# A change to a kernel

A Trainium2 kernel in raw Bass. Each change is traced through the code before it is run; then its result is given, and at the end why.

## The inputs

From the reference program:

~~~python
D_MODEL = 1024
BATCH = 1
SEQ = 512
DEPTH = 2
EPS = 1e-6
MLSTM_HEADS = 4
MLSTM_HEAD_DIM = 128
MLSTM_WIDTH = MLSTM_HEADS * MLSTM_HEAD_DIM
MLSTM_CHUNK = 128
CONV_GROUPS = 4
CONV_CH = D_MODEL // 2
CONV_K = 3
IN0_WIDTH = 4 * MLSTM_WIDTH + 2 * MLSTM_HEADS + 3 * CONV_CH
MIX0_WIDTH = MLSTM_WIDTH + CONV_CH
SB_HEADS = 16
SB_HEAD_DIM = D_MODEL // SB_HEADS
SB_BLOCK = 128
PEER_HEADS = 8
PEER_NKEYS = 128
PEER_EXPERTS = PEER_NKEYS * PEER_NKEYS
PEER_QDIM = 256
PEER_HALF = PEER_QDIM // 2
PEER_TOPK = 16
PEER_TOKEN_BLOCK = 128
kernel_name = "hybrid_mlstm_conv_stickbreak_peer"
_drawn_inputs = setup_inputs
def setup_inputs(seed: int = 0) -> dict:
    key = jax.random.key(seed)
    ks = iter(jax.random.split(key, 40))
    nrm = lambda shape, s: jax.random.normal(next(ks), shape, jnp.float32) * s
    gain = lambda n: 1.0 + 0.02 * jax.random.normal(next(ks), (n,), jnp.float32)
    D = D_MODEL
    inp = {}
    inp["x"] = nrm((BATCH, SEQ, D), 1.0)
    inp["c"] = nrm((BATCH, D), 1.0)
    inp["l0_ada_w"] = nrm((D, 6 * D), 0.2 * D ** -0.5)
    inp["l0_ada_b"] = nrm((6 * D,), 0.01)
    inp["l0_norm_mix"] = gain(D)
    inp["l0_w_in"] = nrm((D, IN0_WIDTH), D ** -0.5)
    inp["l0_b_igate"] = nrm((MLSTM_HEADS,), 0.5)
    inp["l0_b_fgate"] = jnp.linspace(3.0, 6.0, MLSTM_HEADS, dtype=jnp.float32) + nrm((MLSTM_HEADS,), 0.1)
    inp["l0_conv_w"] = nrm((CONV_K, CONV_CH), CONV_K ** -0.5)
    inp["l0_mlstm_norm"] = gain(MLSTM_WIDTH)
    inp["l0_w_out"] = nrm((MIX0_WIDTH, D), MIX0_WIDTH ** -0.5)
    inp["l0_norm_ffn"] = gain(D)
    inp["l0_peer_wq"] = nrm((D, PEER_HEADS * PEER_QDIM), D ** -0.5)
    inp["l0_peer_k1"] = nrm((PEER_NKEYS, PEER_HALF), PEER_HALF ** -0.5)
    inp["l0_peer_k2"] = nrm((PEER_NKEYS, PEER_HALF), PEER_HALF ** -0.5)
    inp["l0_peer_u"] = nrm((PEER_EXPERTS, D), D ** -0.5)
    inp["l0_peer_v"] = nrm((PEER_EXPERTS, D), PEER_HEADS ** -0.5)
    inp["l1_ada_w"] = nrm((D, 6 * D), 0.2 * D ** -0.5)
    inp["l1_ada_b"] = nrm((6 * D,), 0.01)
    inp["l1_norm_mix"] = gain(D)
    inp["l1_w_qkv"] = nrm((D, 3 * D), D ** -0.5)
    inp["l1_q_norm"] = gain(SB_HEAD_DIM)
    inp["l1_k_norm"] = gain(SB_HEAD_DIM)
    inp["l1_w_out"] = nrm((D, D), D ** -0.5)
    inp["l1_norm_ffn"] = gain(D)
    inp["l1_peer_wq"] = nrm((D, PEER_HEADS * PEER_QDIM), D ** -0.5)
    inp["l1_peer_k1"] = nrm((PEER_NKEYS, PEER_HALF), PEER_HALF ** -0.5)
    inp["l1_peer_k2"] = nrm((PEER_NKEYS, PEER_HALF), PEER_HALF ** -0.5)
    inp["l1_peer_u"] = nrm((PEER_EXPERTS, D), D ** -0.5)
    inp["l1_peer_v"] = nrm((PEER_EXPERTS, D), PEER_HEADS ** -0.5)
    return inp
def setup_inputs(seed=0):
    import zlib
    import numpy as np
    out = dict(_drawn_inputs(seed))
    spreads = {}
    factors = {'l0_b_igate': 43.312,
     'l0_mlstm_norm': 2.868,
     'l1_ada_b': 2.75,
     'l1_norm_mix': 3.281,
     'l1_q_norm': 6.577,
     'l1_k_norm': 6.454,
     'l1_norm_ffn': 10.156}
    for name, (base, spread) in spreads.items():
        noise = np.random.default_rng([zlib.crc32(name.encode()), seed]).standard_normal(out[name].shape)
        drawn = base * np.exp(spread * noise) if base else spread * noise
        out[name] = __import__('jax').numpy.asarray(drawn.astype(out[name].dtype))
    for name, factor in factors.items():
        out[name] = (out[name] * factor).astype(out[name].dtype)
    return out
~~~

## The kernel

This version passes the check below. Parts that the changes do not touch are left out, as marked.

~~~python
from contextlib import ExitStack
import concourse.bass as bass
from concourse import mybir
F32 = mybir.dt.float32
F32R = mybir.dt.float32r
BF16 = mybir.dt.bfloat16
U32 = mybir.dt.uint32
ALU = mybir.AluOpType
ACT = mybir.ActivationFunctionType
AX_X = mybir.AxisListType.X
ds = bass.ds
P = 128
SEQ = 512
D = 1024
DC = D // P
# ... lines 16 to 22 left out
NKEYS = 128
GROUP = 8
NGROUP = NKEYS // GROUP
V_TURNS = (NGROUP - 4) // 2
# ... lines 27 to 69 left out
ADA = 6 * DC
def evacuators():
    dense = "a" * NKEYS + "d" * NKEYS
    layer = "d" * N_OUT + "a" * N_WQ + dense
# ... lines 74 to 82 left out
SHIFT = {"n0": (0, 0), "f0": (0, 3 * DC), "n1": (1, 0), "f1": (1, 3 * DC)}
# ... lines 84 to 91 left out
def build(nc, stream, x_t, c, ada, ada_b, gains, gate_b, conv_w, mnorm, keys, qk_norm, u0, v0, u1, v1, out_t):
# ... lines 93 to 116 left out
    mod = sb("mod", [P, 2, ADA])
    adab = sb("adab", [P, 2, ADA])
    gain = sb("gain", [P, 4, DC])
    scol = sb("scol", [P, 4, DC])
    g1p = sb("g1p", [P, 4, DC])
# ... lines 122 to 127 left out
    adacol = sb("adacol", [P, 2])
# ... lines 129 to 219 left out
    part = hot[:, 0, 0].rearrange("p t e -> p (t e)")
# ... lines 221 to 248 left out
    def S(name):
        if name not in sems:
            sems[name] = ctx.enter_context(nc.semaphore(name))
        return sems[name]
# ... lines 253 to 286 left out
    def _(pool):
        def link(ins, n=[0]):
            n[0] += 1
            ins.then_inc(S("pool_link"), 1)
            pool.wait_ge(S("pool_link"), n[0])
        for dst, src in ((adab, ada_b), (gain, gains), (gateb, gate_b), (convw, conv_w), (mnormc, mnorm),
# ... lines 293 to 348 left out
    def _(act):
# ... lines 350 to 356 left out
        def link(ins, n=[0]):
            n[0] += 1
            ins.then_inc(S("act_link"), 1)
            act.wait_ge(S("act_link"), n[0])
# ... lines 361 to 367 left out
        def ada_load(n, off=0):
            wait(act, S("ada_used"), n - 1 + off)
            src = ada[ds(2 * DC + n + off, 1), :, :].rearrange("a p n -> p (a n)")
            act.dma_start(ada_w[:, n % 2, :], src).then_inc(S(f"ada{n % 2}"), 16)
# ... lines 372 to 379 left out
        ada_load(0)
        ada_load(1)
        def norm(tag):
            l, part = SHIFT[tag]
            act.wait_ge(S("norm_var"), normed(tag, "var") + 1)
            act.activation(root_mean[:], root_mean[:], ACT.Sqrt).then_inc(S("norm_std"), 1)
            for k in range(DC):
                act.wait_ge(S("norm_y"), normed(tag, "y") + k + 1)
                act.activation(h_hi[:, k, :], hw[:, k, :], ACT.Identity, bias=mod[:, l, part + k:part + k + 1]
# ... lines 389 to 421 left out
        for m in range(N_IN):
# ... lines 423 to 425 left out
            if ADA_FROM <= m < ADA_FROM + 15:
                ada_load(2 * (m - ADA_FROM) + 2)
                ada_load(2 * (m - ADA_FROM) + 3)
# ... lines 429 to 465 left out
        def peer(layer):
# ... lines 467 to 473 left out
                t = WQ[layer] + m
                high(t + LEAD)
                act.wait_ge(tile_done, t + 1)
                wait(act, S("scores"), past["scores"] + m - 1)
                act.activation(qs[:, m % 2, :], bank[t % RING][:], ACT.Copy
                               ).then_inc(emptied_sem["a"], 1)
                if m:
                    scores_out(m - 1)
            scores_out(N_WQ - 1)
            t0 = DENSE[layer]
            stored = [S(f"gel_stored{s}") for s in range(4)]
            def u_tile(n, off=0, quads=()):
                t, s = t0 + n, n % 4
                high(t + LEAD, off)
                for q in quads:
                    gates_high(q)
                act.wait_ge(tile_done, t + 1 + off)
                wait(act, stored[s], past["gel_stored"] + 16 * (n // 4) + off * 4)
                act.activation(gel[:, s, :], bank[t % RING][:, 0:DENSE_T], ACT.Gelu).then_inc(emptied_sem["a"], 1)
                act.wait_ge(emptied_sem["a"], emptied("a", t) + off)
                act.dma_start(gel_dram[layer][ds(n + off, 1)].rearrange("a p t -> p (a t)"), gel[:, s, :]
                              ).then_inc(stored[s], 16)
            for n in range(4):
                u_tile(n)
            first = 24
            with act.Fori(0, (first - 4) // 4) as i:
                for n in range(4, 8):
                    u_tile(n, i * 4)
            for n in range(first, first + 4):
                u_tile(n)
            act.wait_ge(S("gate_arg"), past["gate_arg"] + 1)
            act.activation(ex[:, 2, :, :], ex[:, 2, :, :], ACT.Exp).then_inc(S("gate_exp"), 1)
            for n in range(first + 4, U_EARLY):
                u_tile(n)
            act.wait_ge(S("ex_tp"), past["ex_tp"] + 3)
            for n in range(3):
                act.activation(exT[:, n, :], misc[n][:], ACT.Copy).then_inc(S("exT"), 1)
            def gates_high(q):
                b, o = q // BATCH_QUADS, QUAD * (q % BATCH_QUADS)
                act.wait_ge(S("g_mm"), past["g_mm"] + q + 1)
                if b >= 2 and o == 0:
                    act.wait_ge(S(f"stored{b % 2}"), past[f"stored{b % 2}"] + 16 * (b // 2))
                act.activation(stage[:, b % 2, :, o:o + QUAD], gbank[q % 2][:, :, 0].rearrange("p t e -> p e t"),
                               ACT.Copy).then_inc(S("g_hi"), 1)
            def store_batch(b):
                act.wait_ge(S("g_out"), past["g_out"] + BATCH_QUADS * (b + 1))
                act.dma_start(g_dram[layer][b].rearrange("p e t -> p (e t)"),
                              stage[:, b % 2, :, :].rearrange("p e t -> p (e t)")).then_inc(S(f"stored{b % 2}"), 16)
            def load_unit(u, off=0):
                if not isinstance(off, int) or u >= 2:
                    act.wait_ge(S("acted"), past["acted"] + UNIT * (u - 1) + off * UNIT)
                b = u % 2
                act.dma_start(gates[:, b, :, :, :], g_dram[layer].rearrange("b p e t -> p b e t")[
                    :, :, ds(u * UNIT + off * UNIT, UNIT), :]).then_inc(S(f"unit{b}"), 16)
                act.dma_start(gin[:, b, :, :], gel_dram[layer].rearrange("e p t -> p e t")[
                    :, ds(u * UNIT + off * UNIT, UNIT), :]).then_inc(S(f"unit{b}"), 16)
            def a_high(n, off=0):
                x = gin[:, n // UNIT % 2, n % UNIT, :]
                act.wait_ge(S("product"), past["product"] + n + 1 + off)
                act.activation(a_hi[:, n // GROUP % 2, n % GROUP, :], x, ACT.Copy).then_inc(S("a_hi"), 1)
            batch_at = {quad_step(BATCH_QUADS * b + BATCH_QUADS - 1) // DC + 1: b for b in range(NBATCH)}
            for n in range(U_EARLY, NKEYS):
                u_tile(n, quads=[q for q in range(QUADS) if quad_step(q) // DC == n])
                if n in batch_at:
                    store_batch(batch_at[n])
                if n == FIRST_UNIT_AT:
                    for s in range(2):
                        act.wait_ge(S(f"stored{s}"), past[f"stored{s}"] + 16 * ((NBATCH + 1 - s) // 2))
                    for s in range(4):
                        act.wait_ge(stored[s], past["gel_stored"] + 16 * (2 * GROUP // 4))
                    for u in range(2):
                        load_unit(u)
                j = n - FIRST_UNIT_AT - 1
                if 0 <= j < GROUP // UNIT:
                    if j:
                        load_unit(j + 1)
                    for m in range(UNIT * j, UNIT * j + UNIT):
# ... lines 551 to 557 stand in the diff
                    if k % UNIT == 0 and (turn or u < NKEYS // UNIT):
# ... lines 559 to 573 stand in the diff
        def root(m):
            act.wait_ge(S("qk_var"), m + 1)
            act.activation(qrs[:], qrs[:], ACT.Sqrt).then_inc(S("qk_std"), 1)
        def v_out(k):
            act.wait_ge(S("av_tp"), k + 1)
            act.activation(av[:, :, k * P:(k + 1) * P], misc[k % 2][:].rearrange("p (c n) -> p c n", c=CH),
                           ACT.Copy).then_inc(S("av_out"), 1)
# ... lines 581 to 586 stand in the diff
                act.activation(qsq[:, m % 2, :], bank[t % RING][:], ACT.Square)
                act.activation(qf[:, m % 2, :], bank[t % RING][:], ACT.Copy
                               ).then_inc(emptied_sem["a"], 1)
            else:
                if m < 2 * DC + 2:
                    act.wait_ge(S("qk_done"), m - 1)
                wait(act, S("av_tp"), m - 2 * DC - 1)
                act.activation(qf[:, m % 2, :], bank[t % RING][:], ACT.Copy
                               ).then_inc(emptied_sem["a"], 1)
            if 1 <= m <= 2 * DC:
                root(m - 1)
            if m > 2 * DC:
                v_out(m - 2 * DC - 1)
        v_out(DC - 1)
        act.preload_act_table_set("natural_log_exp_and_others")
        act.activation(negtri_r[:], negtri[:], ACT.Copy)
        act.activation(negones_r[:], ones[:], ACT.Copy, scale=-1.0).then_inc(S("neg"), 1)
        def sticks(h):
            for j in range(CH):
                act.wait_ge(S("z_abs"), CH * h + j + 1)
                zs = sp[:, h % 2, j, j * P:]
                act.activation(zs, zs, ACT.Exp, scale=-1.0).then_inc(S("z_exp"), 1)
                act.wait_ge(S("z_exp"), CH * h + j + 1)
                act.activation(zs, zs, ACT.Ln, bias=1.0).then_inc(S("z_ln"), 1)
        def stick_highs(h):
            wait(act, S("logw"), CH * h)
            for j in range(CH):
                act.wait_ge(S("sp"), CH * h + j + 1)
                act.activation(sp_hi[:, j, j * P:], sp[:, h % 2, j, j * P:], ACT.Copy
                               ).then_inc(S("sp_hi"), 1)
        def weights(h):
            for j in range(CH):
                act.wait_ge(S("logw"), CH * h + together[j])
                wait(act, S("att_out"), h)
                act.activation(att[:, j, j * P:], zq(h, j, j), ACT.Exp).then_inc(S("att"), 1)
        def mixed(h):
            o = HD * (h % 2)
            act.wait_ge(S("att_out"), h + 1)
            act.activation(h_hi[o:o + HD, h // 2, :], obank(h)[o:o + HD, :], ACT.Copy
                           ).then_inc(S("o_hi"), 1)
        sticks(0)
        stick_highs(0)
        for h in range(SB_HEADS):
            if h + 1 < SB_HEADS:
                sticks(h + 1)
            if h:
                mixed(h - 1)
            weights(h)
            if h + 1 < SB_HEADS:
                stick_highs(h + 1)
        mixed(SB_HEADS - 1)
        projected_out(1)
        peer(1)
        for m in range(DC):
            act.wait_ge(emptied_sem["d"], emptied("d", N_TILES - 1) - DC + m + 1)
            act.dma_start(out_t[:, m, :], xT[:, m, :]).then_inc(S("out_stored"), 16)
    @block.tensor
    def _(pe):
        def tile(t, hi, lo, off=0, ready=None, width=SEQ, more=None):
            b = bank[t % RING]
            pe.wait_ge(split_lo, t + 1 + off)
            if t >= RING:
                k = EVAC[t - RING]
                pe.wait_ge(emptied_sem[k], emptied(k, t - RING) + off)
            for k in range(DC):
                if ready:
                    ready(k)
                wh = w_hi[:, t % RING, k * P:(k + 1) * P]
                wl = w_lo[:, t % RING, k * P:(k + 1) * P]
                out = b[:, 0:width]
                pe.matmul(out, wh, hi(k), start=(k == 0), stop=False)
                pe.matmul(out, wh, lo(k), start=False, stop=False)
                mm = pe.matmul(out, wl, hi(k), start=False, stop=(k == DC - 1))
            if more:
                mm = more(b)
            mm.then_inc(tile_done, 1)
        def h_tile(t, **kw):
# ... lines 664 to 806 left out
        def peer(layer):
# ... lines 808 to 880 left out
            def v_tiles(g, i=0, turn=0):
                pe.wait_ge(S("acted"), past["acted"] + GROUP * (g + 1) + (i * 16 if turn else 0))
                last = not turn and g == NGROUP - 1
                if last:
                    pe.wait_ge(S("added"), past["added"] + PICKS)
                for k in range(GROUP):
                    tile(t0 + NKEYS + g * GROUP + k, lambda b: a_hi[:, g % 2, b, :],
                         lambda b: a_lo[:, g % 2, b, :], off=i * 16 if turn else 0, width=DENSE_T,
                         more=add_fetched(k) if last else None)
            v_tiles(0)
            with pe.Fori(0, V_TURNS) as i:
                for half in range(2):
                    v_tiles(1 + half, i, 1)
            for g in range(1 + 2 * V_TURNS, NGROUP):
                v_tiles(g)
# ... lines 896 to 900 left out
            pe.matmul(misc[2 + m % 2][:], halfones[:], qsq[:, m % 2, :], start=True, stop=True
                      ).then_inc(S("qk_ss"), 1)
        def turn_v(k):
            pe.wait_ge(emptied_sem["a"], emptied("a", QKV1 + 2 * DC + k))
            wait(pe, S("av_out"), k - 1)
            for j in range(CH):
                last = pe.transpose(misc[k % 2][:, j * P:(j + 1) * P], qf[:, k % 2, j * P:(j + 1) * P],
                                    ident[:])
            last.then_inc(S("av_tp"), 1)
        for m in range(N_QKV):
            if m == 0:
                first_tiles("n1", QKV1)
            elif m >= 2:
                h_tile(QKV1 + m)
            if 1 <= m <= 2 * DC:
                square_sums(m - 1)
            if m > 2 * DC:
                turn_v(m - 2 * DC - 1)
        turn_v(DC - 1)
        pe.wait_ge(S("neg"), 1)
        pe.wait_ge(S("qk_done"), 2 * DC)
        pe.wait_ge(S("av_out"), DC)
        def logits(h):
            o, m = HD * (h % 2), h // 2
            for j in range(CH):
                if 2 <= h and j < 3:
                    pe.wait_ge(S("att"), CH * (h - 2) + together[j])
                pe.matmul(zq(h, j, j), ak[o:o + HD, m, j * P:(j + 1) * P], aq[o:o + HD, m, j * P:],
                          start=(j < 3), stop=False, skip_group_check=True)
                last = pe.matmul(zq(h, j, j)[:, 0:P], identb[:], masked[:], start=False, stop=True,
                                 skip_group_check=True)
                if j != 2:
                    last.then_inc(S("z"), 2 if j == 3 else 1)
        def log_weights(h):
            pe.wait_ge(S("sp_hi"), CH * (h + 1))
            pe.wait_ge(S("sp_lo"), CH * (h + 1))
            for j in range(CH):
                for part_ in (sp_hi, sp_lo):
                    last = pe.matmul(zq(h, j, j), negtri_r[:], part_[:, j, j * P:], start=False, stop=True,
                                     skip_group_check=True)
                    for n in range(j + 1, CH):
                        last = pe.matmul(zq(h, j, n), negones_r[:], part_[:, n, n * P:], start=False,
                                         stop=True, skip_group_check=True)
                if j != 2:
                    last.then_inc(S("logw"), 2 if j == 3 else 1)
        def weighted(h):
            o = HD * (h % 2)
            if h >= 2:
                pe.wait_ge(S("o_hi"), h - 1)
                pe.wait_ge(S("o_lo"), h - 1)
            for j in range(CH):
                pe.wait_ge(S("att"), CH * h + j + 1)
                last = pe.matmul(obank(h)[o:o + HD, j * P:], av[:, j, h * HD:(h + 1) * HD],
                                 att[:, j, j * P:], start=(j == 0), stop=(j == CH - 1), skip_group_check=True)
            last.then_inc(S("att_out"), 1)
        logits(0)
        for h in range(SB_HEADS):
            if h + 1 < SB_HEADS:
                logits(h + 1)
            if h:
                weighted(h - 1)
            log_weights(h)
        weighted(SB_HEADS - 1)
        pe.wait_ge(S("o_lo"), SB_HEADS)
        for m in range(N_OUT):
            h_tile(OUT1 + m)
        peer(1)
    @block.vector
    def _(dve):
        links = [0]
        def link(ins):
            links[0] += 1
            ins.then_inc(S("dve_link"), 1)
            dve.wait_ge(S("dve_link"), links[0])
        def ada_dot(n, dst, off=0):
            s = n % 2
            dve.wait_ge(S(f"ada{s}"), 16 * (n // 2 + 1) + (off * 8))
# ... lines 978 to 984 stand in the diff
            if k == 0:
                dve.tensor_copy(acc[:], sq[:, 0, :]).then_inc(S("norm_acc"), 1)
            else:
                dve.wait_ge(S("norm_acc"), normed(tag, "acc") + k)
                dve.tensor_tensor(acc[:], acc[:], sq[:, k % 2, :], ALU.add).then_inc(S("norm_acc"), 1)
        def root(tag):
            dve.wait_ge(S("norm_sum"), normed(tag, "sum") + 1)
            dve.tensor_scalar(root_mean[:], misc[0][:, 0:CH], EPS, None, ALU.add).then_inc(S("norm_var"), 1)
            dve.wait_ge(S("norm_std"), normed(tag, "std") + 1)
            link(dve.reciprocal(root_mean[:], root_mean[:]))
            wide = [P, CH, P]
            spread = (ident[:].unsqueeze(1).to_broadcast(wide), root_mean[:].unsqueeze(2).to_broadcast(wide))
            dve.tensor_tensor(diag[:, 0], *spread, ALU.mult).then_inc(S("norm_diag"), 1)
            link(dve.tensor_tensor(acc[:].rearrange("p (c t) -> p c t", c=CH), *spread, ALU.mult))
            dve.wait_ge(S("norm_diag"), normed(tag, "diag") + 1)
            dve.tensor_tensor(diag[:, 1], acc[:].rearrange("p (c t) -> p c t", c=CH), diag[:, 0].bitcast(F32),
                              ALU.subtract).then_inc(S("norm_diag"), 1)
            dve.wait_ge(S("norm_rstd"), normed(tag, "rstd") + 1)
        def norm(tag, n):
            l, part = SHIFT[tag]
            for k in range(DC):
                dve.scalar_tensor_tensor(out=hw[:, k, :], in0=xT[:, k, :], scalar=scol[:, n, k:k + 1], in1=misc[1][:],
                                         op0=ALU.mult, op1=ALU.mult).then_inc(S("norm_y"), 1)
            for k in range(DC):
                dve.wait_ge(S("norm_y"), normed(tag, "y") + k + 1)
                dve.wait_ge(S("norm_hi"), normed(tag, "hi") + k + 1)
                dve.scalar_tensor_tensor(out=h_lo[:, k, :], in0=hw[:, k, :], scalar=mod[:, l, part + k:part + k + 1],
                                         in1=h_hi[:, k, :].bitcast(F32), op0=ALU.add, op1=ALU.subtract
                                         ).then_inc(S("norm_lo"), 1)
        def x_update(t, m, n, off=0, width=SEQ):
            dve.wait_ge(tile_done, t + 1 + off)
            if emptied("d", t) > DC:
                dve.wait_ge(emptied_sem["d"], emptied("d", t) - DC + off)
            x = xT[:, m, 0:width]
            dve.scalar_tensor_tensor(out=x, in0=bank[t % RING][:, 0:width], scalar=g1p[:, n, m:m + 1],
                                     in1=x, op0=ALU.mult, op1=ALU.add
                                     ).then_inc(emptied_sem["d"], 1)
        dve.wait_ge(S("silu"), 1)
        for k in range(DC):
            add_square("n0", k)
        dve.wait_ge(S("small_landed"), 16 * 7)
        link(dve.tensor_scalar(qkn[:, 0:1], qkn[:, 0:1], float(HD) ** -0.5, None, ALU.mult))
        root("n0")
        def first_low(k):
            dve.wait_ge(S("norm_hi"), normed("n0", "hi") + k + 1)
            dve.scalar_tensor_tensor(out=h_lo[:, k, :], in0=hw[:, k, :], scalar=mod[:, 0, k:k + 1],
                                     in1=h_hi[:, k, :].bitcast(F32), op0=ALU.add, op1=ALU.subtract
                                     ).then_inc(S("norm_lo"), 1)
        for k in range(DC):
            dve.wait_ge(S(f"ada_first{k}"), 16)
            for n in range(2):
                last = dve.tensor_tensor_reduce(ada_first[:, k, n, :], ada_first[:, k, n, :], cvec[:], 1.0, 0.0,
                                                ALU.mult, ALU.add, mod[:, 0, n * DC + k:n * DC + k + 1])
            link(last)
            dve.tensor_tensor(mod[:, 0, k:k + 1], mod[:, 0, k:k + 1], adab[:, 0, k:k + 1], ALU.add)
            link(dve.tensor_tensor(mod[:, 0, DC + k:DC + k + 1], mod[:, 0, DC + k:DC + k + 1],
                                   adab[:, 0, DC + k:DC + k + 1], ALU.add))
            link(dve.scalar_tensor_tensor(out=scol[:, 0, k:k + 1], in0=mod[:, 0, DC + k:DC + k + 1], scalar=1.0,
                                          in1=gain[:, 0, k:k + 1], op0=ALU.add, op1=ALU.mult))
            dve.scalar_tensor_tensor(out=hw[:, k, :], in0=xT[:, k, :], scalar=scol[:, 0, k:k + 1], in1=misc[1][:],
                                     op0=ALU.mult, op1=ALU.mult).then_inc(S("norm_y"), 1)
            if k:
                first_low(k - 1)
        first_low(DC - 1)
        dve.wait_ge(emptied_sem["a"], 1)
        dve.tensor_scalar(li[:], li[:], gateb[:, 0:1], None, ALU.add)
        link(dve.tensor_scalar(lf[:], lf[:], gateb[:, 1:2], None, ALU.add))
        dve.tensor_scalar(t1[:].bitcast(U32), lf[:].bitcast(U32), NO_SIGN, None, ALU.bitwise_and
                          ).then_inc(S("row_abs"), 1)
        H = P // 2
        dve.memset(v_nat[:, :, P:], 1.0)
        dve.memset(scanb[:, :, :, 0:H], 0.0)
        dve.memset(scanm[:, :, :, 0:H], LOWEST)
        link(dve.memset(small[:], 0.0))
        dve.wait_ge(S("row_ln"), 1)
        link(dve.scalar_tensor_tensor(out=scanb[:, 0, :, H:], in0=lf[:], scalar=0.0, in1=t1[:],
                                      op0=ALU.min, op1=ALU.subtract))
# ... lines 1062 to 1065 left out
        scan(scanb, ALU.add)
# ... lines 1067 to 1072 left out
        for k in range(CH):
            link(dve.tensor_tensor(small[:, 1, k:k + 1], small[:, 0, k:k + 1], cm[:, k, P - 1:P], ALU.max))
            link(dve.tensor_tensor(small[:, 0, k + 1:k + 2], small[:, 1, k:k + 1], bsum[:, k, P - 1:P], ALU.add))
# ... lines 1076 to 1079 left out
        dve.tensor_tensor(emrow[:], mrow[:], bsum, ALU.add).then_inc(S("row_m"), 1)
        def first_ada(n):
            ada_dot(n, mod[:, 0, 2 * DC + n:2 * DC + n + 1])
        for n in range(4):
            first_ada(n)
# ... lines 1085 to 1087 left out
        for n in range(4, 2 * (11 - ADA_FROM)):
            first_ada(n)
# ... lines 1090 to 1098 left out
        def head_work(h, step):
# ... lines 1100 to 1115 left out
            elif step == 1:
# ... lines 1117 to 1120 left out
                for k in range(1, CH - 1):
                    src = misc[3][:, 2 * P:] if k == 1 else misc[0][:, 0:2 * P]
                    last = dve.scalar_tensor_tensor(out=state[:, k, :], in0=state[:, k - 1, :],
                                                    scalar=decay_b[:, h, k:k + 1], in1=src, op0=ALU.mult,
                                                    op1=ALU.add)
# ... lines 1126 to 1135 left out
            else:
                dve.wait_ge(S("hm"), h + 1)
                dve.wait_ge(S("hm_ss"), h + 1)
                dve.tensor_scalar(w2, misc[3][:], 1.0 / P, EPS, ALU.mult, ALU.add).then_inc(S("hm_var"), 1)
# ... lines 1140 to 1158 left out
        def convolve(k):
# ... lines 1160 to 1163 left out
            for n in (1, 2):
                link(dve.scalar_tensor_tensor(out=chT[:, k, n:], in0=ccT[:, k, 0:SEQ - n],
                                              scalar=convw[:, k, 2 - n:3 - n], in1=chT[:, k, n:],
                                              op0=ALU.mult, op1=ALU.add))
            dve.tensor_tensor(y, y, cbT[:, k, :], ALU.mult).then_inc(S("conv"), 1)
        for m in range(11, N_IN):
            if m < ADA_FROM + 16:
                for n in (2 * (m - ADA_FROM), 2 * (m - ADA_FROM) + 1):
                    first_ada(n)
# ... lines 1173 to 1180 left out
        dve.wait_ge(S("ada_used"), 4 * DC)
        link(dve.tensor_tensor(mod[:, 0, 2 * DC:], mod[:, 0, 2 * DC:], adab[:, 0, 2 * DC:], ALU.add))
        columns(1, 0, 3 * DC)
        dve.tensor_scalar(g1p[:, 0, :], mod[:, 0, 2 * DC:3 * DC], 1.0, None, ALU.add)
        link(dve.tensor_scalar(g1p[:, 1, :], mod[:, 0, 5 * DC:6 * DC], 1.0, None, ALU.add))
# ... lines 1186 to 1192 left out
        def peer(layer):
# ... lines 1194 to 1214 left out
            def choose(h):
                link(dve.tensor_tensor(
                    cand[:].rearrange("p c (a b) -> p c a b", a=TOPK),
                    v16[:, :, h, 0, :].unsqueeze(3).to_broadcast([P, CH, TOPK, TOPK]),
                    v16[:, :, h, 1, :].unsqueeze(2).to_broadcast([P, CH, TOPK, TOPK]), ALU.add))
# ... lines 1220 to 1231 left out
            for half in range(2):
                for c_ in range(CH):
# ... lines 1234 to 1238 left out
                    last = dve.tensor_reduce(ex[:, half, c_, :, :], pick[:], AX_X, ALU.add)
# ... lines 1240 to 1244 left out
            link(dve.tensor_reduce(red[:], ex[:, 2, :, :, :], AX_X, ALU.add))
# ... lines 1246 to 1251 left out
            dve.scalar_tensor_tensor(out=expert[:], in0=last_ex[0], scalar=float(NKEYS), in1=last_ex[1],
                                     op0=ALU.mult, op1=ALU.add).then_inc(S("picked"), 1)
# ... lines 1254 to 1259 left out
            dve.tensor_copy(share[0:FETCHED, :], misc[3][0:FETCHED, PICKS:2 * PICKS]).then_inc(S("picked"), 1)
            dve.wait_ge(S("picked"), past["picked"] + 3)
            dve.wait_ge(S("exT"), past["exT"] + 3)
            link(dve.tensor_copy(part, exT[:, 2, :]))
            link(dve.tensor_tensor(exT[:, 3, :], exT[:, 2, :], part.bitcast(F32), ALU.subtract))
            link(dve.tensor_copy(exT[:, 2, :], part.bitcast(F32)))
            def low(t, off=0):
                s = t % RING
                dve.wait_ge(split_hi, t + 1 + off)
                dve.tensor_tensor(w_lo[:, s, :], raw[:, s, :], w_hi[:, s, :].bitcast(F32),
                                  ALU.subtract).then_inc(split_lo, 1)
            def one_hots(q):
                tok = slice(QUAD * q, QUAD * q + QUAD)
                full = [P, 2, QUAD, NKEYS]
                if q >= 2:
                    dve.wait_ge(S("g_mm"), past["g_mm"] + q - 1)
                dve.tensor_tensor(hot[:, q % 2], iota[:].unsqueeze(1).unsqueeze(1).to_broadcast(full),
                                  exT[:, 0:2, tok].unsqueeze(3).to_broadcast(full),
                                  ALU.is_equal).then_inc(S("hot"), 1)
                dve.wait_ge(S("hot"), past["hot"] + q + 1)
                dve.tensor_tensor(plane[:, q % 2].rearrange("p t n e -> p n t e"),
                                  hot[:, q % 2, 1].bitcast(F32).unsqueeze(1).to_broadcast(full),
                                  exT[:, 2:4, tok].unsqueeze(3).to_broadcast(full),
                                  ALU.mult).then_inc(S("one"), 1)
            def gates_out(q):
                b, o = q // BATCH_QUADS, QUAD * (q % BATCH_QUADS)
                sums = stage[:, b % 2, :, o:o + QUAD]
                dve.wait_ge(S("g_hi"), past["g_hi"] + q + 1)
                dve.tensor_tensor(sums, sums, gbank[q % 2][:, :, 1].rearrange("p t e -> p e t"), ALU.add
                                  ).then_inc(S("g_out"), 1)
            one_hots(0)
            one_hots(1)
            dve.wait_ge(split_lo, DENSE[layer] + U_EARLY + LOW_AHEAD)
            q = 0
            for n in range(U_EARLY, U_GATED):
                low(DENSE[layer] + n + LOW_AHEAD)
                while q < QUADS and quad_step(q) < (n + 1) * DC:
                    if q + 2 < QUADS:
                        one_hots(q + 2)
                    gates_out(q)
                    q += 1
            def dot(j):
                if j == 0:
                    dve.wait_ge(S("h_rows"), past["h_rows"] + 1)
                row = u_rows[:, j % U_ROWS, :]
                dve.wait_ge(S(f"u_row{j % U_ROWS}"), past["u_row"] + 16 * (j // U_ROWS + 1))
                dve.tensor_tensor_reduce(row, row, gbank[0][:].rearrange("p t n e -> p (t n e)"), 1.0, 0.0, ALU.mult,
                                         ALU.add, z[:, j:j + 1]).then_inc(S("dotted"), 1)
            def add_row(j):
                if j == 0:
                    dve.wait_ge(S("z_gel"), past["z_gel"] + 1)
                    link(dve.tensor_tensor(share[:], share[:], z[:], ALU.mult))
                row = v_rows[:, j % V_ROWS, :]
                dve.wait_ge(S(f"v_row{j % V_ROWS}"), past["v_row"] + 16 * (j // V_ROWS + 1))
                if j == 0:
                    add = dve.tensor_scalar(fetched[:], row, share[:, 0:1], None, ALU.mult)
                else:
                    dve.wait_ge(S("added"), past["added"] + j)
                    add = dve.scalar_tensor_tensor(out=fetched[:], in0=row, scalar=share[:, j:j + 1], in1=fetched[:],
                                                   op0=ALU.mult, op1=ALU.add)
                add.then_inc(S("added"), 1)
            def product(n, off=0):
                u, j = n // UNIT, n % UNIT
                if j == 0:
                    dve.wait_ge(S(f"unit{u % 2}"), past["unit"] + 32 * (u // 2 + 1) + off * (16 // UNIT))
                x = gin[:, u % 2, j, :]
                dve.tensor_tensor(x.rearrange("p (b t) -> p b t", b=NBATCH),
                                  x.rearrange("p (b t) -> p b t", b=NBATCH),
                                  gates[:, u % 2, :, j, :], ALU.mult).then_inc(S("product"), 1)
            def a_low(n, off=0):
                hi, lo = a_hi[:, n // GROUP % 2, n % GROUP, :], a_lo[:, n // GROUP % 2, n % GROUP, :]
                dve.wait_ge(S("a_hi"), past["a_hi"] + n + 1 + off)
                dve.tensor_tensor(lo, gin[:, n // UNIT % 2, n % UNIT, :], hi.bitcast(F32), ALU.subtract
                                  ).then_inc(S("acted"), 1)
            def fetched_row(tile):
                if tile < PICKS:
                    dot(tile)
# ... lines 1337 to 1343 stand in the diff
                        low(DENSE[layer] + NKEYS + v + LOW_AHEAD)
                    if n < NKEYS:
                        product(n)
                    fetched_row(NKEYS - U_GATED - 1 + v)
                    if n < NKEYS:
                        a_low(n)
# ... lines 1350 to 1362 stand in the diff
                    fetched_row(n - U_GATED - 1)
                m = UNIT * (n - FIRST_UNIT_AT - 1)
                if 0 <= m < GROUP:
                    for j in range(UNIT):
                        product(m + j)
# ... lines 1368 to 1385 stand in the diff
            dve.wait_ge(S("qk_std"), m + 1)
            link(dve.reciprocal(qrs[:], qrs[:]))
            which, k = divmod(m, DC)
            dve.scalar_tensor_tensor(out=(aq, ak)[which][:, k, :], in0=qf[:, m % 2, :],
# ... lines 1390 to 1395 stand in the diff
            for j in range(CH):
                dve.wait_ge(S("z"), CH * h + together[j])
                dve.tensor_scalar(sp[:, h % 2, j, j * P:].bitcast(U32), zq(h, j, j).bitcast(U32),
                                  NO_SIGN, None, ALU.bitwise_and).then_inc(S("z_abs"), 1)
            for j in range(CH):
                dve.wait_ge(S("z_ln"), CH * h + j + 1)
                dve.scalar_tensor_tensor(out=sp[:, h % 2, j, j * P:], in0=zq(h, j, j), scalar=0.0,
                                         in1=sp[:, h % 2, j, j * P:], op0=ALU.max, op1=ALU.add
                                         ).then_inc(S("sp"), 1)
        def stick_lows(h):
            for j in range(CH):
                dve.wait_ge(S("sp_hi"), CH * h + j + 1)
                dve.tensor_tensor(sp_lo[:, j, j * P:], sp[:, h % 2, j, j * P:], sp_hi[:, j, j * P:].bitcast(F32),
                                  ALU.subtract).then_inc(S("sp_lo"), 1)
        def mixed_low(h):
            o = HD * (h % 2)
            dve.wait_ge(S("o_hi"), h + 1)
            dve.tensor_tensor(h_lo[o:o + HD, h // 2, :], obank(h)[o:o + HD, :],
                              h_hi[o:o + HD, h // 2, :].bitcast(F32), ALU.subtract).then_inc(S("o_lo"), 1)
        sticks(0)
        stick_lows(0)
        for h in range(SB_HEADS):
            if h + 1 < SB_HEADS:
                sticks(h + 1)
            if h:
                mixed_low(h - 1)
            if h + 1 < SB_HEADS:
                stick_lows(h + 1)
        mixed_low(SB_HEADS - 1)
        output(1)
        peer(1)
    ctx.close()
def kernel(**inputs):
    import numpy as np
    import concourse.bacc as bacc
    from concourse.bass_utils import run_bass_kernel_spmd as run
    a = {k: np.asarray(v) for k, v in inputs.items()}
    def tiles(w):
        return w.reshape(DC, P, -1, P).transpose(2, 1, 0, 3).reshape(-1, P, D)
    def expert_tiles(u, v):
        ut = u.reshape(P, NKEYS, DC, P).transpose(1, 3, 2, 0).reshape(NGROUP, GROUP, P, D)
        vt = v.reshape(P, NGROUP, GROUP, DC, P).transpose(1, 3, 0, 2, 4).reshape(NGROUP, DC, P, D)
        return [ut.reshape(-1, P, D), vt.reshape(-1, P, D)]
    def col(v, n=D):
        return v.reshape(n // P, P).T
    w_in = a["l0_w_in"]
    W = HEADS * P
    gate_tile = np.zeros((D, P), w_in.dtype)
    gate_tile[:, 0:HEADS] = w_in[:, 4 * W:4 * W + HEADS]
    gate_tile[:, 32:32 + HEADS] = w_in[:, 4 * W + HEADS:4 * W + 2 * HEADS]
    stream = np.concatenate(
        [tiles(gate_tile), tiles(w_in[:, 0:3 * W]), tiles(w_in[:, 4 * W + 2 * HEADS:]),
         tiles(w_in[:, 3 * W:4 * W]), tiles(a["l0_w_out"]), tiles(a["l0_peer_wq"])] + expert_tiles(a["l0_peer_u"], a["l0_peer_v"]) +
        [tiles(a["l1_w_qkv"]), tiles(a["l1_w_out"]), tiles(a["l1_peer_wq"])] +
        expert_tiles(a["l1_peer_u"], a["l1_peer_v"]))
    data = {
        "stream": stream,
        "x_t": a["x"].reshape(SEQ, DC, P).transpose(2, 1, 0),
        "c": a["c"].reshape(D),
        "ada": np.concatenate([a[f"l{l}_ada_w"].T.reshape(ADA, P, D) for l in range(2)]),
        "ada_b": np.stack([col(a[f"l{l}_ada_b"], ADA * P) for l in range(2)], 1),
        "gains": np.stack([col(a[n]) for n in ("l0_norm_mix", "l0_norm_ffn", "l1_norm_mix", "l1_norm_ffn")], 1),
        "gate_b": np.stack([a["l0_b_igate"], a["l0_b_fgate"]], 1),
        "conv_w": a["l0_conv_w"].reshape(3, HEADS, P).transpose(2, 1, 0),
        "mnorm": col(a["l0_mlstm_norm"], W),
        "keys": np.stack([np.stack([a[f"l{l}_peer_k{n}"].T for n in (1, 2)], 1) for l in range(2)], 1),
        "qk_norm": np.stack([np.concatenate([a[n], a[n]]) for n in ("l1_q_norm", "l1_k_norm")], 1),
    }
    data.update({f"{n}{l}": a[f"l{l}_peer_{n}"] for l in range(2) for n in ("u", "v")})
    data = {k: np.ascontiguousarray(v) for k, v in data.items()}
    nc = bacc.Bacc("TRN2", target_bir_lowering=False, num_devices=1)
    args = [nc.dram_tensor(k + "_dram", v.shape, F32, kind="ExternalInput").ap() for k, v in data.items()]
    out_t = nc.dram_tensor("out_dram", (P, DC, SEQ), F32, kind="ExternalOutput").ap()
    build(nc, *args, out_t)
    r = run(nc, [{k + "_dram": v for k, v in data.items()}], core_ids=[0])
    return r.results[0]["out_dram"].transpose(2, 1, 0).reshape(1, SEQ, D)
~~~

## The check

Each version is built for the chip and then run in the instruction-level simulator with its race detector on. The run must end, and the outputs must be finite and agree with the reference within bounds. A version can fail by a data race, a semaphore race, a deadlock, NaN or inf, wrong values, a read of memory that it has not written, or a refusal by the build. The simulator fills memory that was never written with NaN and refuses most reads of bytes that still belong to an earlier tile.

## Change 1, to the kernel above

~~~diff
--- before.py
+++ after.py
@@ -551,7 +551,7 @@
                         a_high(m)
             for s in range(4):
                 act.wait_ge(stored[s], past["gel_stored"] + 16 * (NKEYS // 4))
-            def v_tiles(g, first_ada, i=0, turn=0):
+            def v_tiles(g, i=0, turn=0):
                 for k in range(GROUP):
                     high(t0 + NKEYS + g * GROUP + k + LEAD, i * 16 if turn else 0)
                     u = ((g + 1) * GROUP + k) // UNIT + 1
@@ -559,15 +559,15 @@
                         load_unit(u, i * (2 * GROUP // UNIT) if turn else 0)
                     if turn or g < NGROUP - 1:
                         a_high((g + 1) * GROUP + k, i * 16 if turn else 0)
-                    if layer == 0 and k in (0, 2, 4):
-                        ada_load(first_ada + k // 2, i * 6 if turn else 0)
+                    if layer == 0 and k == 0:
+                        ada_load(4 * DC + g)
                     if layer == 0 and not turn and g == NGROUP - 1:
                         square("n1", k, (emptied_sem["d"], emptied("d", t0 + NKEYS + g * GROUP + k)))
             for g in range(NGROUP):
                 if g * GROUP == V_FETCH_AT:
                     act.wait_ge(S("dotted"), past["dotted"] + PICKS)
                     act.activation(z[:], z[:], ACT.Gelu).then_inc(S("z_gel"), 1)
-                v_tiles(g, 4 * DC + 3 * g)
+                v_tiles(g)
         projected_out(0)
         peer(0)
         norm("n1")
@@ -581,6 +581,9 @@
         for m in range(N_QKV):
             t = QKV1 + m
             high(t + LEAD)
+            if m < 2 * DC:
+                ada_load(4 * DC + NGROUP + 2 * m)
+                ada_load(4 * DC + NGROUP + 2 * m + 1)
             act.wait_ge(tile_done, t + 1)
             if m < 2 * DC:
                 wait(act, S("qk_done"), m - 1)
@@ -978,7 +981,7 @@
             dve.tensor_tensor_reduce(ada_w[:, s, :], ada_w[:, s, :], cvec[:], 1.0, 0.0, ALU.mult, ALU.add,
                                      dst).then_inc(S("ada_used"), 1)
         def columns(n, l, part):
-            dve.scalar_tensor_tensor(out=scol[:, n, :], in0=mod[:, l, part + DC:part + 2 * DC], scalar=1.0,
+            return dve.scalar_tensor_tensor(out=scol[:, n, :], in0=mod[:, l, part + DC:part + 2 * DC], scalar=1.0,
                                      in1=gain[:, n, :], op0=ALU.add, op1=ALU.mult)
         def add_square(tag, k):
             dve.wait_ge(S("norm_sq"), normed(tag, "sq") + k + 1)
@@ -1337,7 +1340,7 @@
                 add = tile - (NKEYS - U_GATED - 1) - V_FETCH_AT
                 if 0 <= add < PICKS:
                     add_row(add)
-            def v_tiles(g, first_ada):
+            def v_tiles(g):
                 for k in range(GROUP):
                     n, v = (g + 1) * GROUP + k, g * GROUP + k
                     if v + LOW_AHEAD < NKEYS:
@@ -1350,13 +1353,8 @@
                     x_update(DENSE[layer] + NKEYS + v, k, 2 * layer + 1, width=SEQ if g == NGROUP - 1 else DENSE_T)
                     if layer == 0 and g == NGROUP - 1 and k:
                         add_square("n1", k - 1)
-                    if layer == 0 and k in (1, 3, 5):
-                        n = first_ada + k // 2
-                        ada_dot(n, adacol[:, n % 2:n % 2 + 1])
-                        dve.wait_ge(S("ada_used"), n + 1)
-                        dve.tensor_copy(mod[:, 1, n - 4 * DC:n - 4 * DC + 1], adacol[:, n % 2:n % 2 + 1]
-                                        ).then_inc(S("ada_col"), 1)
-                        dve.wait_ge(S("ada_col"), n - 4 * DC + 1)
+                    if layer == 0 and k == 1:
+                        ada_dot(4 * DC + g, mod[:, 1, g:g + 1])
             for n in range(U_GATED, NKEYS):
                 low(DENSE[layer] + n + LOW_AHEAD)
                 if n > U_GATED:
@@ -1368,18 +1366,18 @@
                     for j in range(UNIT):
                         a_low(m + j)
             for g in range(NGROUP):
-                v_tiles(g, 4 * DC + 3 * g)
+                v_tiles(g)
         output(0)
         peer(0)
         add_square("n1", DC - 1)
         root("n1")
-        link(dve.tensor_tensor(mod[:, 1, :], mod[:, 1, :], adab[:, 1, :], ALU.add))
-        columns(2, 1, 0)
-        columns(3, 1, 3 * DC)
-        dve.tensor_scalar(g1p[:, 2, :], mod[:, 1, 2 * DC:3 * DC], 1.0, None, ALU.add)
-        link(dve.tensor_scalar(g1p[:, 3, :], mod[:, 1, 5 * DC:6 * DC], 1.0, None, ALU.add))
+        dve.wait_ge(S("ada_used"), 4 * DC + NGROUP)
+        link(dve.tensor_tensor(mod[:, 1, 0:2 * DC], mod[:, 1, 0:2 * DC], adab[:, 1, 0:2 * DC], ALU.add))
+        link(columns(2, 1, 0))
         norm("n1", 2)
         for m in range(2 * DC):
+            for n in (2 * m, 2 * m + 1):
+                ada_dot(4 * DC + NGROUP + n, mod[:, 1, 2 * DC + n:2 * DC + n + 1])
             dve.wait_ge(S("qk_ss"), m + 1)
             dve.tensor_scalar(qrs[:], misc[2 + m % 2][:], 1.0 / HD, EPS, ALU.mult, ALU.add
                               ).then_inc(S("qk_var"), 1)
@@ -1390,6 +1388,11 @@
                                      scalar=qkn[:, which:which + 1], in1=qrs[:], op0=ALU.mult, op1=ALU.mult
                                      ).then_inc(S("qk_done"), 1)
             dve.wait_ge(S("qk_done"), m + 1)
+        dve.wait_ge(S("ada_used"), 10 * DC)
+        link(dve.tensor_tensor(mod[:, 1, 2 * DC:], mod[:, 1, 2 * DC:], adab[:, 1, 2 * DC:], ALU.add))
+        columns(3, 1, 3 * DC)
+        dve.tensor_scalar(g1p[:, 2, :], mod[:, 1, 2 * DC:3 * DC], 1.0, None, ALU.add)
+        link(dve.tensor_scalar(g1p[:, 3, :], mod[:, 1, 5 * DC:6 * DC], 1.0, None, ALU.add))
         def sticks(h):
             if h >= 2:
                 dve.wait_ge(S("sp_lo"), CH * (h - 1))
~~~

### Trace

1. Hunks in order.
 - ACT `v_tiles`: loses `first_ada`. `ada_load` goes from three per group to one, `ada_load(4 * DC + g)` at k == 0. Touches `ada_w`, `ada0/1`, `ada_used`.
 - ACT caller: `v_tiles(g)`.
 - ACT QKV loop: two `ada_load` calls for each m < 16.
 - `columns`: now returns its instruction.
 - DVE `v_tiles`: loses its argument. Three dots through `adacol` and semaphore `ada_col` become one dot straight into `mod[:, 1, g:g+1]` at k == 1.
 - DVE after `peer(0)`: waits for 48, adds bias on columns 0..15 only, links `columns(2, 1, 0)`.
 - DVE QKV loop: two dots per m into `mod[:, 1, 16 + n]`.
 - DVE after that loop: waits for 80, biases columns 16..47, writes `scol[:, 3]`, `g1p[:, 2]` and `g1p[:, 3]`.

2. Is every layer-1 column loaded once? `src` is row `2 * DC + n` = 16 + n of 96 rows.
 - Layer 0 has loads n = 0, 1, then 2..31 over fifteen values of m.
 - The V phase gives n = 32..47, rows 48..63. These are layer-1 columns 0..15, matching `mod[:, 1, g]`.
 - QKV gives n = 48 + 2m and 49 + 2m: m=0 gives 48, 49; m=7 gives 62, 63; m=15 gives 78, 79. Row 95 is the last row.
 - The dot at m=15 writes `mod` columns 46 and 47. All 48 columns are covered, with none out of bounds.

3. Do the semaphore values still match? A dot waits for `16 * (n // 2 + 1)` on `ada{n % 2}`.
 - n=32 waits `ada0` >= 272: even loads 0..32 number 17, and 17*16 = 272.
 - n=47 waits `ada1` >= 384, its 24th load.
 - n=79 waits `ada1` >= 640, its 40th.
 - Each slot has its own semaphore. Load n waits `ada_used` >= n - 1, so dots 0..n-2 are complete. Dot n-2 itself waited for the previous full count on that semaphore, so two DMAs never share one in flight. The Trainium skill's DMA page warns of exactly that sharing, and the wait excludes it.

4. Can the DMA overwrite `ada_w` under a dot? Load 34 goes to slot 0, last used by dot 32, and waits `ada_used` >= 33, which dot 32 raises on completion. Load 50 waits 49, which is dot 48. The same holds for load 79, which waits 78 and so dot 77. No overlap of the slot remains.

5. Can the V phase deadlock?
 - ACT group 0, k=0: load 32 waits 31, already met because DVE waited `ada_used` >= 32 after layer 0's dots. Group 1: load 33 waits 32.
 - Group 2: load 34 waits 33, raised by DVE in group 0, k=1. Group 15: load 47 waits 46, raised in group 13.
 - DVE dot g at k=1 needs the load issued by ACT at k=0 of the same group. That load follows `a_high` for k=0, whose product DVE issued at k=0. In the last group there is no `a_high`, and the load precedes ACT's `square` work. That load is never held by DVE's later steps there.

6. Removed waits in DVE `v_tiles`: `ada_used >= n + 1` and `ada_col`. Did neighbours lean on them as drains?
 - `a_low` reads `gin` after `a_hi`, which ACT raises only after waiting `product`.
 - `x_update` rereads `xT[:, m]` after waiting `emptied("d", t) - DC`, the previous group's update of the same column.
 - `add_row` waits `added`, and `add_square` waits `norm_acc`. `dot` writes distinct `z` columns.
 - The removed waits otherwise protected only the `adacol` to `mod` copy, which is gone. The direct destination is the form `first_ada` uses for layer 0, an fp32 [P, 1] in SBUF.

7. Reads of the first 16 columns. `dve.wait_ge(S("ada_used"), 4 * DC + NGROUP)` is 32 + 16 = 48, exactly the dots 0..47, all issued by then. The bias add is linked before `columns(2, 1, 0)` reads columns 8..15, and that is linked before `norm` reads `scol[:, 2, k]`. The Trainium skill's Vector page says DRAIN does not make a same-engine read-after-write safe, so both links matter, and both are present. ACT reads `mod[:, 1, 0..7]` as bias after `norm_y`, which DVE raises after those links.

8. Can the QKV loop deadlock?
 - ACT m=0: loads 48 and 49 wait 47 and 48, both reached before DVE leaves `peer(0)`. DVE m=0 then does dots 48 and 49.
 - ACT m=1: loads 50 and 51 wait 49 and 50. DVE m=0 does these dots before it waits for `qk_ss`, so nothing from ACT m=1 is needed.
 - ACT m=2: loads 52 and 53 wait 51 and 52, DVE's m=1 dots. They follow DVE's m=0 body, which needs `qk_std` 1 from `root(0)`, issued at ACT m=1, and `qk_ss` 1 from `square_sums(0)`, in PE's m=1 turn. PE needs the `emptied_sem["a"]` increment from ACT m=0, if the left-out lines wait on it.
 - ACT m=15: loads wait 77 and 78, the dots of DVE m=14. That body follows DVE m=13, needing `root(13)` at ACT m=14. Each edge points backward.
 - Could the new wait stop weights? `high(t + LEAD)` comes before the loads, and earlier turns issued the highs for PE's current tiles. The cycle does not close.

9. Does the concurrent `mod` traffic conflict? During QKV, DVE writes columns 16..47. ACT's `norm("n1")` reads only 0..7, and DVE's own `norm` has waited for every `norm_hi`. The byte ranges are disjoint.

10. Later readers.
 - `ada_used` >= 80 (`10 * DC`) is reached by dots 0..79, all before the wait in program order.
 - The bias add on 16..47 is linked. `columns(3, 1, 24)` reads 32..39, and `g1p` reads 16..23 and 40..47.
 - The final link follows `columns` on the same FIFO engine, and many links come before `peer(1)` uses `scol[:, 3]`. `output(1)`, which scales by `g1p[:, 2]`, runs after the `sticks` work.
 - Layer 0 never reads index 2 or 3 in the printed lines, so the delay exposes nothing unwritten.

11. Names: `columns` returning is harmless to `columns(1, 0, 3 * DC)`. Loop variable `n` in the DVE QKV loop shadows nothing read afterwards. `adacol` stays allocated and merely unused, so space does not grow.

12. `ada_w` and `cvec` now live through layer 1's QKV phase. Might `qf`, `qsq`, `aq`, `ak` or `av` share their bytes? The allocation lines are left out, so this stays open; no printed line shows an alias.

13. Weighing: no printed line yields a fault. The riskiest new access is the pair of `ada_w` refills per QKV turn. It is closed by `wait(act, S("ada_used"), n - 1 + off)` together with DVE doing its dots ahead of the `qk_ss` wait. The expected result is a pass, with the unseen layout of `ada_w` and `cvec` as the remaining doubt.

Verdict before the run: it passes the check (chance of passing: 84 in 100).

### Result

The version passed the check.

## Why change 1 passed

A near version failed with a data race:

~~~text
RaceCondition: Single-core race (core 0)
READ(scol_64) without proper synchronization with prior op WRITE(scol_64) which is DVE instruction #2044, but this READ is only synchronized with DVE instructions through #2043.
Prior Instruction I-24394 : DVE TensorScalarPtr wait:S[dve_link]>=227 out=[dt.float32@scol_64_set+16:[[32, 128], [1, 8]]] in=[dt.float32@mod_61_set+56:[[96, 128], [1, 8]], 1, dt.float32@gain_63_set+16:[[32, 128], [1, 8]]] op0=AluOpType.add reverse0=False op1=AluOpType.mult reverse1=False apply_transpose=False is_tensor_scalar_addr=False is_scalar_tensor_tensor=True is_tensor_tensor_scan=False negate_second_output=False 
[cut]
~~~

From that version to this one:

~~~diff
--- before.py
+++ after.py
@@ -982,5 +982,5 @@
                                      dst).then_inc(S("ada_used"), 1)
         def columns(n, l, part):
-            dve.scalar_tensor_tensor(out=scol[:, n, :], in0=mod[:, l, part + DC:part + 2 * DC], scalar=1.0,
+            return dve.scalar_tensor_tensor(out=scol[:, n, :], in0=mod[:, l, part + DC:part + 2 * DC], scalar=1.0,
                                      in1=gain[:, n, :], op0=ALU.add, op1=ALU.mult)
         def add_square(tag, k):
@@ -1374,5 +1374,5 @@
         dve.wait_ge(S("ada_used"), 4 * DC + NGROUP)
         link(dve.tensor_tensor(mod[:, 1, 0:2 * DC], mod[:, 1, 0:2 * DC], adab[:, 1, 0:2 * DC], ALU.add))
-        columns(2, 1, 0)
+        link(columns(2, 1, 0))
         norm("n1", 2)
         for m in range(2 * DC):
~~~

The easiest break is the read of `scol[:, 2, k]` in `norm("n1", 2)`. The old code ran `columns(2, 1, 0)` with no link, but three more DVE instructions followed, and the closing `link(dve.tensor_scalar(g1p[:, 3, :], ...))` made DVE wait on a later completion, which covered it. This change moves that tail behind the QKV loop, so `columns` now stands directly before `norm`. `link(columns(2, 1, 0))`, possible because `columns` now returns its instruction, adds the increment and the wait.

The near version lacks both. Its message names the write to `scol_64_set+16`, eight wide: index 2 times 8. Its input is `mod_61_set+56`, that is 48 + 8, the scale columns of layer 1. It is DVE #2044, and the read is synchronized only through #2043, likely the linked bias add, matching `wait:S[dve_link]>=227` on the write. The reader is likely the first `scalar_tensor_tensor` in `norm`.

The deciding rule is in the message, and the Trainium skill's Vector page agrees: the DRAIN does not make a same-engine read-after-write safe, and a `[P,1]` scalar operand was measured stale with no semaphore. The near version on a chip: not run.

The trace in hindsight. The forecast was right. Step 7 decided it: it names the link on `columns(2, 1, 0)` ahead of the `scol[:, 2, k]` read and gives the right rule. The slot counts in steps 2 to 4 and the `ada_used` chains in steps 5 and 8 recount correctly. 

One phrase in step 10 goes beyond the print: "many links come before `peer(1)`". After `columns(3, 1, 3 * DC)` the printed lines there show one link, on `g1p[:, 3, :]`, which suffices for `columns` too.

Step 8 rested partly on left-out lines (PE's wait on `emptied_sem["a"]`, the value of `LEAD`), and step 12 left open whether `ada_w` or `cvec` shares bytes with QKV buffers. The pass settles these doubts for the simulator.

To carry over. When a block of Vector instructions closed by one linked instruction is split or partly moved, check that each result read by the next Vector instruction, above all a [P, 1] scalar operand, still has a completion wait between write and read.
